# A change to a kernel

A Trainium2 kernel in Tile. Each change is traced through the code before it is run; then its result is given, and at the end why.

## The inputs

From the reference program:

~~~python
D_MODEL = 1024
BATCH = 1
SEQ = 512
DEPTH = 2
DEC_BATCH = 1
DEC_SEQ = 256
PAST_LEN = 128
N_MIXERS = 2
N_ATTN_LAYERS = (DEPTH + 1) // 2
N_FNET_LAYERS = DEPTH // 2
DA_HEADS = 8
DA_HEAD_DIM = D_MODEL // DA_HEADS // 2
ROPE_THETA = 10000.0
Q_BLOCK = 128
FNET_GROUPS = 4
FNET_GROUP_DIM = D_MODEL // FNET_GROUPS
MEM_TOKENS = 256
XA_HEADS = 4
XA_HEAD_DIM = D_MODEL // XA_HEADS
D_FF = 2816
CONV_WIDTH = 3
NORM_EPS = 1e-6
SUBLN_EPS = 1e-5
kernel_name = "hybrid_diffattn_fnet_encoder"
_drawn_inputs = setup_inputs
def setup_inputs(seed: int = 0) -> dict:
    key = jax.random.key(seed)
    ks = jax.random.split(key, 28)
    D, F = D_MODEL, D_FF
    def w(k, shape, fan_in):
        return jax.random.normal(k, shape, jnp.float32) * (fan_in ** -0.5)
    def gain(k, shape):
        return 1.0 + 0.05 * jax.random.normal(k, shape, jnp.float32)
    return {
        "x_prompt": jax.random.normal(ks[0], (BATCH, SEQ, D), jnp.float32),
        "x_sample": jax.random.normal(ks[1], (DEC_BATCH, DEC_SEQ, D), jnp.float32),
        "mem_prompt": jax.random.normal(ks[2], (BATCH, MEM_TOKENS, D), jnp.float32),
        "mem_sample": jax.random.normal(ks[3], (DEC_BATCH, MEM_TOKENS, D), jnp.float32),
        "norm_mix_g": gain(ks[4], (DEPTH, D)),
        "norm_xattn_g": gain(ks[5], (DEPTH, D)),
        "norm_mem_g": gain(ks[6], (DEPTH, D)),
        "norm_ffn_g": gain(ks[7], (DEPTH, D)),
        "final_norm_g": gain(ks[8], (D,)),
        "attn_w_qkv": w(ks[9], (N_ATTN_LAYERS, D, 3 * D), D),
        "attn_lambda_q1": 0.1 * jax.random.normal(ks[10], (N_ATTN_LAYERS, DA_HEAD_DIM), jnp.float32),
        "attn_lambda_k1": 0.1 * jax.random.normal(ks[11], (N_ATTN_LAYERS, DA_HEAD_DIM), jnp.float32),
        "attn_lambda_q2": 0.1 * jax.random.normal(ks[12], (N_ATTN_LAYERS, DA_HEAD_DIM), jnp.float32),
        "attn_lambda_k2": 0.1 * jax.random.normal(ks[13], (N_ATTN_LAYERS, DA_HEAD_DIM), jnp.float32),
        "attn_subln_g": gain(ks[14], (N_ATTN_LAYERS, 2 * DA_HEAD_DIM)),
        "attn_w_o": w(ks[15], (N_ATTN_LAYERS, D, D), D),
        "fnet_w_in": w(ks[16], (N_FNET_LAYERS, D, D), D),
        "fnet_w_out": w(ks[17], (N_FNET_LAYERS, D, D), D),
        "xattn_w_q": w(ks[18], (DEPTH, D, D), D),
        "xattn_w_kv": w(ks[19], (DEPTH, D, 2 * D), D),
        "xattn_w_o": w(ks[20], (DEPTH, D, D), D),
        "ffn_w_up": w(ks[21], (DEPTH, D, 2 * F), D),
        "ffn_conv_w": w(ks[22], (DEPTH, CONV_WIDTH, F), CONV_WIDTH),
        "ffn_conv_b": 0.02 * jax.random.normal(ks[23], (DEPTH, F), jnp.float32),
        "ffn_w_down": w(ks[24], (DEPTH, F, D), F),
    }
def setup_inputs(seed=0):
    import zlib
    import numpy as np
    out = dict(_drawn_inputs(seed))
    spreads = {}
    factors = {'norm_xattn_g': 8.0, 'norm_mem_g': 6.307, 'attn_lambda_q1': 8.0, 'ffn_conv_b': 4.632}
    for name, (base, spread) in spreads.items():
        noise = np.random.default_rng([zlib.crc32(name.encode()), seed]).standard_normal(out[name].shape)
        drawn = base * np.exp(spread * noise) if base else spread * noise
        out[name] = __import__('jax').numpy.asarray(drawn.astype(out[name].dtype))
    for name, factor in factors.items():
        out[name] = (out[name] * factor).astype(out[name].dtype)
    return out
~~~

## The kernel

This version passes the check below. Parts that the changes do not touch are left out, as marked.

~~~python
import math
from contextlib import ExitStack, contextmanager
import concourse.bass as bass
import concourse.tile as tile
from concourse import mybir
from concourse.masks import make_identity
from concourse._compat import with_exitstack
F32 = mybir.dt.float32
F32R = mybir.dt.float32r
AF = mybir.ActivationFunctionType
ALU = mybir.AluOpType
AX = mybir.AxisListType
PSUM = bass.MemoryType.PSUM
P = 128
D = 1024
KC = D // P
SP_, SS_ = 512, 256
T = SP_ + SS_
M = 512
GROUPS = ((0, SP_), (SP_, SS_))
NTC = T // P
DFF = 2816
NFF = DFF // P
DA_HEADS = 8
XA_HEADS = 4
FG = 4
EPS = 1e-6
SUB_EPS = 1e-5
LAMBDA_INIT = 0.8 - 0.6 * math.exp(-0.3 * 0)
FF_BLOCKS = ((0, 6), (6, 12), (12, 17), (17, 22))
V_MIX, V_XAT, V_MEM, V_FFN = 0, 16, 32, 48
V_FIN = 64
V_SUB = 72
V_CW = 73
V_CB = V_CW + 2 * 3 * NFF
NVEC = V_CB + 2 * NFF
@with_exitstack
def trunk_kernel(ctx: ExitStack, tc: tile.TileContext, a: dict):
    nc = tc.nc
    f32 = lambda ap: ap.bitcast(F32)
    def move(out, in_):
        nc.sync.dma_start(out=f32(out), in_=f32(in_))
    cpool = ctx.enter_context(tc.tile_pool(name="cpool", bufs=1))
    wpool = ctx.enter_context(tc.tile_pool(name="wpool", bufs=1))
    pages = ctx.enter_context(tc.tile_pool(name="pages", bufs=1))
    small = ctx.enter_context(tc.tile_pool(name="small", bufs=1))
    ident = cpool.tile([P, P], F32, name="ident")
    make_identity(nc, ident)
    ones = cpool.tile([P, 1], F32, name="ones")
    nc.vector.memset(ones, 1.0)
    mhalf = cpool.tile([P, 4], F32, name="mhalf")
    nc.vector.memset(mhalf, -0.5)
    vec = cpool.tile([P, NVEC], F32, name="vec")
    nc.sync.dma_start(out=vec, in_=a["vec"])
    def col(c, n=1):
        return vec[:, c:c + n]
    def dram(name, shape):
        return tc.dram_tile(shape, F32, name=name)
    q_scr = dram("q_scr", [DA_HEADS, 2, 2, 64, T])
    k_scr = dram("k_scr", [DA_HEADS, 2, 2, 64, T])
    v_scr = dram("v_scr", [2, NTC, P, D])
    xk_scr = [dram(f"xk_scr{i}", [2, KC, P, M]) for i in range(2)]
    xv_scr = [dram(f"xv_scr{i}", [2, 4, P, D]) for i in range(2)]
    x_scr = {n: tc.dram_tile([KC, P, T], F32, name=f"x_scr{n}") for n in (1, 3, 4)}
    @contextmanager
    def banks(name, **counts):
        with tc.tile_pool(name=f"ps_{name}", bufs=1, space=PSUM, reuse_waits="tile") as pool:
            phase.append((pool, counts))
            yield
            phase.pop()
    phase = []
    def bank(tag, name):
        pool, counts = phase[-1]
        return pool.tile([P, 512], F32, tag=tag, name=name, bufs=counts[tag])
    def psg(name):
        return bank("g", name)
    def pss(name):
        return bank("s", name)
    def page(which, name):
        return pages.tile([P, T], F32R, tag=which, name=name, bufs=16)
    def load_w(src, k, n, name, pool_l=False):
        raw = wpool.tile([P, k, n], F32, tag="raw", name=f"r_{name}", bufs=2)
        nc.sync.dma_start(out=raw, in_=src)
        hi = wpool.tile([P, k, n], F32R, tag="whi", name=f"h_{name}", bufs=3)
        nc.scalar.copy(out=hi, in_=raw)
        lo = wpool.tile([P, k, n], F32R, tag="wlo", name=f"l_{name}", bufs=3)
        eng = nc.gpsimd if pool_l else nc.vector
        eng.tensor_tensor(out=lo, in0=raw, in1=f32(hi), op=ALU.subtract)
        return hi, lo
    def mm3(ps, w, x, first, last):
        (wh, wl), (xh, xl) = w, x
        nc.tensor.matmul(out=ps, lhsT=wh, rhs=xh, start=first, stop=False)
        nc.tensor.matmul(out=ps, lhsT=wh, rhs=xl, start=False, stop=False)
        nc.tensor.matmul(out=ps, lhsT=wl, rhs=xh, start=False, stop=last)
    def gemm(ps, w, acts, sl):
        n = len(acts)
        for kc in range(n):
            mm3(ps, (w[0][:, kc, :], w[1][:, kc, :]),
                (acts[kc][0][:, sl], acts[kc][1][:, sl]), kc == 0, kc == n - 1)
    def split(hi, lo, src):
        nc.scalar.copy(out=hi, in_=src)
        nc.vector.tensor_tensor(out=lo, in0=src, in1=f32(hi), op=ALU.subtract)
    def scaled_split(hi, lo, src, g):
        nc.scalar.activation(hi, src, AF.Copy, scale=g)
        nc.vector.scalar_tensor_tensor(out=lo, in0=src, scalar=g, in1=f32(hi),
                                       op0=ALU.mult, op1=ALU.subtract)
    class Stats:
        def __init__(self, name, width=T):
            self.name = name
            self.acc = small.tile([P, T], F32, tag="acc", name=f"acc_{name}", bufs=1)
            self.seen = set()
            self.rs = small.tile([P, NTC], F32, tag="rs", name=f"rs_{name}", bufs=3)
            self.n = 0
        def add(self, src, off, n):
            self.n += 1
            sl = slice(off, off + n)
            if off not in self.seen:
                self.seen.add(off)
                nc.scalar.activation(self.acc[:, sl], src, AF.Square)
                return
            sq = small.tile([P, 512], F32, tag="sq", name=f"sq_{self.name}{self.n}", bufs=2)
            nc.scalar.activation(sq[:, :n], src, AF.Square)
            nc.gpsimd.tensor_tensor(out=self.acc[:, sl], in0=self.acc[:, sl], in1=sq[:, :n],
                                    op=ALU.add)
        def finish(self, groups=GROUPS):
            for off, n in groups:
                j0, nj = off // P, n // P
                rstd(self.rs[:, j0:j0 + nj], self.acc, off, nj, D, EPS, f"{self.name}{off}")
            return self.rs
    def rstd(out, sq, off, nj, dim, eps, name):
        pt = pss(f"pt_{name}")
        for j in range(nj):
            nc.tensor.matmul(out=pt[:, j:j + 1], lhsT=sq[:, off + j * P:off + (j + 1) * P],
                             rhs=ones, start=True, stop=True)
        ms = small.tile([P, 4], F32, tag="ms", name=f"ms_{name}", bufs=4)
        nc.vector.tensor_scalar(out=ms[:, :nj], in0=pt[:, :nj], scalar1=1.0 / dim, scalar2=eps,
                                op0=ALU.mult, op1=ALU.add)
        nc.gpsimd.tensor_tensor(out=out, in0=ms[:, :nj], in1=mhalf[:, :nj], op=ALU.pow)
    def bcast_rows(ps, rs, nj):
        for j in range(nj):
            nc.tensor.transpose(out=ps[:, j * P:(j + 1) * P],
                                in_=rs[:, j:j + 1].broadcast_to([P, P]), identity=ident)
    def bcast_all(rs, pool, name, groups=GROUPS, tag="rbc", bufs=1, width=T):
        rb = pool.tile([P, width], F32, tag=tag, name=name, bufs=bufs)
        for off, n in groups:
            pb = pss(f"pb_{name}{off}")
            bcast_rows(pb, rs[:, off // P:(off + n) // P], n // P)
            nc.scalar.copy(out=rb[:, off:off + n], in_=pb[:, :n])
        return rb
    def new_acts(which, name):
        return [(page(which, f"{name}h{c}"), page(which, f"{name}l{c}")) for c in range(KC)]
    def mem_prepare(pool, layer, rbc_m):
        acts = []
        for c in range(KC):
            t = pool.tile([P, M], F32, tag="m5", name=f"mt{layer}_{c}", bufs=3)
            nc.sync.dma_start(out=t, in_=a["memT"][:, c, :])
            nc.vector.scalar_tensor_tensor(out=t, in0=t, scalar=col(V_MEM + 8 * layer + c),
                                           in1=rbc_m, op0=ALU.mult, op1=ALU.mult)
            hi = pool.tile([P, M], F32R, tag="mnh", name=f"mnh{layer}_{c}", bufs=KC)
            lo = pool.tile([P, M], F32R, tag="mnl", name=f"mnl{layer}_{c}", bufs=KC)
            nc.scalar.copy(out=hi, in_=t)
            nc.gpsimd.tensor_tensor(out=lo, in0=t, in1=f32(hi), op=ALU.subtract)
            acts.append((hi, lo))
        return acts
    def spill(pool, tag, bufs, ps, dst_hi, dst_lo, name, scale=None):
        n = ps.shape[-1]
        hi = pool.tile([P, 512], F32, tag=tag, name=f"sph_{name}", bufs=bufs)[:, :n].bitcast(F32R)
        lo = pool.tile([P, 512], F32, tag=tag, name=f"spl_{name}", bufs=bufs)[:, :n].bitcast(F32R)
        if scale is None:
            split(hi, lo, ps)
        else:
            scaled_split(hi, lo, ps, scale)
        move(dst_hi, hi)
        move(dst_lo, lo)
    def mem_kv(pool, layer, acts):
        for n in range(KC):
            w = load_w(a["xk"][layer, n], KC, P, f"xk{layer}_{n}", True)
            ps = psg(f"xk{layer}_{n}")
            gemm(ps, w, acts, slice(0, M))
            spill(pool, "m5", 3, ps, xk_scr[layer][0, n], xk_scr[layer][1, n], f"k{layer}_{n}")
        for cb in range(4):
            w2 = [load_w(a["xv"][layer, cb, h], 4, 256, f"xv{layer}_{cb}{h}", True) for h in range(2)]
            for mc in range(4):
                ps = psg(f"xv{layer}_{cb}{mc}")
                token_major(ps[:, :256], acts, mc, w2)
                cs = slice(cb * 256, (cb + 1) * 256)
                spill(pool, "m5", 3, ps[:, :256], xv_scr[layer][0, mc, :, cs], xv_scr[layer][1, mc, :, cs],
                      f"v{layer}_{cb}{mc}")
    def token_major(ps, acts, tcn, w2):
        ts = slice(tcn * P, (tcn + 1) * P)
        for kc in range(KC):
            wh, wl = w2[kc // 4]
            xh, xl = acts[kc]
            nc.tensor.matmul(out=ps, lhsT=xh[:, ts], rhs=wh[:, kc % 4, :], start=kc == 0, stop=False)
            nc.tensor.matmul(out=ps, lhsT=xh[:, ts], rhs=wl[:, kc % 4, :], start=False, stop=False)
            nc.tensor.matmul(out=ps, lhsT=xl[:, ts], rhs=wh[:, kc % 4, :], start=False,
                             stop=kc == KC - 1)
    def residual(pool_x, wname, acts, x_src, x_dst, out_name, tag, bufs, each, w_src=None):
        tiles = []
        for n in range(KC):
            w = load_w(a[wname][n] if w_src is None else w_src(n), KC, P, f"{out_name}w{n}")
            xo = pool_x.tile([P, T], F32, tag="xo", name=f"{out_name}o{n}", bufs=2)
            nc.sync.dma_start(out=xo, in_=x_src[n] if not callable(x_src) else x_src(n))
            xn = pool_x.tile([P, T], F32, tag=tag, name=f"{out_name}x{n}", bufs=bufs)
            for off, ln in GROUPS:
                sl = slice(off, off + ln)
                ps = psg(f"{out_name}{n}_{off}")
                gemm(ps[:, :ln], w, acts, sl)
                nc.vector.tensor_tensor(out=xn[:, sl], in0=ps[:, :ln], in1=xo[:, sl], op=ALU.add)
                each(n, xn, off, ln)
            if x_dst is not None:
                nc.sync.dma_start(out=x_dst[n], in_=xn)
            tiles.append(xn)
        return tiles
    def feed(stats, acts, gcol):
        def each(n, xn, off, ln):
            sl = slice(off, off + ln)
            scaled_split(acts[n][0][:, sl], acts[n][1][:, sl], xn[:, sl], col(gcol + n))
            stats.add(xn[:, sl], off, ln)
        return each
    def cross_attention(layer, acts, rs, pq, po):
        with tc.tile_pool(name=f"xa{layer}", bufs=1, reuse_waits="tile") as pool:
            rs16 = pool.tile([P, NTC], F32, name=f"rs16_{layer}")
# ... lines 224 to 226 left out
            def query(n):
                w = load_w(a["xq"][layer, n], KC, P, f"xq{layer}_{n}")
                for off, ln in GROUPS:
                    sl = slice(off, off + ln)
                    ps = psg(f"xq{layer}_{n}_{off}")
                    gemm(ps[:, :ln], w, acts, sl)
                    split(q[n][0][:, sl], q[n][1][:, sl], ps[:, :ln])
            def load_head(h):
                kt, vt = [], []
                for i in range(2):
                    t = pool.tile([P, 2, M], F32R, tag=f"kt{i}", name=f"kt{layer}_{h}{i}", bufs=2)
                    move(t, xk_scr[layer][i, 2 * h:2 * h + 2].rearrange("c p m -> p c m"))
                    kt.append(t)
                    t = pool.tile([P, 4, 256], F32R, tag=f"vt{i}", name=f"vt{layer}_{h}{i}", bufs=2)
                    move(t, xv_scr[layer][i, :, :, h * 256:(h + 1) * 256].rearrange("c p e -> p c e"))
                    vt.append(t)
                return kt, vt
            def softmax(h, u, kt):
                nm = f"{layer}_{h}{u}"
                m0 = 0 if u < 2 else 256
                sc = bank("c", f"xs{nm}").rearrange("p (c m) -> p c m", c=2)
                for qc in range(2):
                    ts = slice((2 * u + qc) * P, (2 * u + qc + 1) * P)
                    for i in range(2):
                        qh, ql = q[2 * h + i]
                        kh, kl = kt[0][:, i, m0:m0 + 256], kt[1][:, i, m0:m0 + 256]
                        nc.tensor.matmul(out=sc[:, qc], lhsT=qh[:, ts], rhs=kh, start=i == 0, stop=False)
                        nc.tensor.matmul(out=sc[:, qc], lhsT=qh[:, ts], rhs=kl, start=False, stop=False)
                        nc.tensor.matmul(out=sc[:, qc], lhsT=ql[:, ts], rhs=kh, start=False, stop=i == 1)
                mx = pool.tile([P, 2], F32, tag="mx", name=f"mx{nm}", bufs=3)
                nc.vector.reduce_max(out=mx, in_=sc, axis=AX.X)
                nc.vector.scalar_tensor_tensor(out=mx, in0=mx, scalar=-1.0, in1=rs16[:, 2 * u:2 * u + 2],
                                               op0=ALU.mult, op1=ALU.mult)
                p = pool.tile([P, 2, 256], F32, tag="p", name=f"p{nm}", bufs=3)
                sm = pool.tile([P, 2], F32, tag="sm", name=f"sm{nm}", bufs=3)
                for qc in range(2):
                    nc.scalar.activation(p[:, qc], sc[:, qc], AF.Exp, bias=mx[:, qc:qc + 1],
                                         scale=rs16[:, 2 * u + qc:2 * u + qc + 1],
                                         accum_out=sm[:, qc:qc + 1])
                nc.vector.reciprocal(out=sm, in_=sm)
                for qc in range(2):
                    nc.vector.tensor_scalar(out=p[:, qc], in0=p[:, qc], scalar1=sm[:, qc:qc + 1],
                                            scalar2=None, op0=ALU.mult)
                return p
            def values(h, u, p, vt):
                nm = f"{layer}_{h}{u}"
                tp = pss(f"xt{nm}").rearrange("p (c m) -> p c m", c=2)
                for mc in range(2):
                    for qc in range(2):
                        nc.tensor.transpose(out=tp[:, mc, qc * P:(qc + 1) * P],
                                            in_=p[:, qc, mc * P:(mc + 1) * P], identity=ident)
                ph = pool.tile([P, 2, 256], F32R, tag="ph", name=f"ph{nm}", bufs=2)
                pl = pool.tile([P, 2, 256], F32R, tag="pl", name=f"pl{nm}", bufs=2)
                split(ph, pl, tp)
                av = pss(f"xav{nm}").rearrange("p (c m) -> p c m", c=2)
                for ec in range(2):
                    es = slice(ec * P, (ec + 1) * P)
                    for mc in range(2):
                        vc = mc if u < 2 else 2 + mc
                        mm3(av[:, ec], (vt[0][:, vc, es], vt[1][:, vc, es]), (ph[:, mc], pl[:, mc]),
                            mc == 0, mc == 1)
                for ec in range(2):
                    us = slice(u * 256, (u + 1) * 256)
                    split(o[2 * h + ec][0][:, us], o[2 * h + ec][1][:, us], av[:, ec])
# ... lines 291 to 303 left out
    def ffn(layer, pool, acts, rs, xr, ph_page, each_last):
        rbc = bcast_all(rs, pool, f"rbcf{layer}")
        hs_buf = []
        for i in range(2):
            hb = pool.tile([P, T + 3], F32, name=f"hs{layer}{i}")
# ... lines 309 to 311 left out
        for b, (j0, j1) in enumerate(FF_BLOCKS):
            hid = []
            for j in range(j0, j1):
# ... lines 315 to 326 left out
                c1 = pool.tile([P, W1], F32, tag="c1", name=f"c1_{nm}", bufs=2)
                nc.scalar.activation(c1, hs[:, 1:1 + W1], AF.Identity, scale=cw(1),
                                     bias=col(V_CB + layer * NFF + j))
                c2 = pool.tile([P, W1], F32, tag="c2", name=f"c2_{nm}", bufs=1)
                nc.vector.scalar_tensor_tensor(out=c2, in0=hs[:, 0:W1], scalar=cw(0), in1=c1,
                                               op0=ALU.mult, op1=ALU.add)
                c3 = pool.tile([P, W1], F32, tag="c1", name=f"c3_{nm}", bufs=2)
                nc.vector.scalar_tensor_tensor(out=c3, in0=hs[:, 2:2 + W1], scalar=cw(2), in1=c2,
                                               op0=ALU.mult, op1=ALU.add)
                ge = pool.tile([P, W1], F32, tag="ge", name=f"ge_{nm}", bufs=2)
                nc.scalar.activation(ge, c3, AF.Gelu_apprx_tanh)
                h = pool.tile([P, T], F32, tag="h", name=f"h_{nm}", bufs=1)
                gr = pool.tile([P, T], F32, tag="gr", name=f"gr_{nm}", bufs=1)
# ... lines 340 to 362 left out
    nlam = cpool.tile([P, 1], F32, name="nlam")
    gsub = cpool.tile([P, 1], F32, name="gsub")
    nc.vector.tensor_scalar(out=gsub, in0=col(V_SUB), scalar1=1.0 - LAMBDA_INIT, scalar2=None, op0=ALU.mult)
    acts_a = new_acts("pa", "xa")
    with banks("a1", g=4, s=4), tc.tile_pool(name="a1", bufs=1, reuse_waits="tile") as pool:
        st = Stats("x0")
        each = feed(st, acts_a, V_MIX)
        for c in range(KC):
            xc = pool.tile([P, T], F32, tag="xc", name=f"xc{c}", bufs=2)
            nc.sync.dma_start(out=xc, in_=a["xT"][:, c, :])
            for off, ln in GROUPS:
                each(c, xc, off, ln)
        lamv = pool.tile([P, 4, 64], F32, name="lamv")
        nc.sync.dma_start(out=lamv, in_=a["lam"].broadcast_to([P, 4, 64]))
        lprod = pool.tile([P, 2, 64], F32, name="lprod")
        lsum = pool.tile([P, 2], F32, name="lsum")
# ... lines 379 to 383 left out
        cs = pool.tile([P, 2, SP_], F32, name="cs")
        nc.sync.dma_start(out=cs, in_=a["rope"])
        rs0 = st.finish()
        rs8 = cpool.tile([P, NTC], F32, name="rs8")
        nc.vector.tensor_scalar(out=rs8, in0=rs0, scalar1=1.0 / 8.0, scalar2=None, op0=ALU.mult)
        rbc0 = bcast_all(rs0, pool, "rbc0")
        csk = pool.tile([P, 2, T], F32, name="csk")
        for i in range(2):
            for off, ln in GROUPS:
                nc.vector.tensor_tensor(out=csk[:, i, off:off + ln], in0=cs[:, i, :ln],
                                        in1=rbc0[:, off:off + ln], op=ALU.mult)
        for hp in range(4):
            for isk in range(2):
                nm = f"{'k' if isk else 'q'}{hp}"
                wa = load_w(a["qk"][hp, isk, 0], KC, P, f"{nm}a")
                wb = load_w(a["qk"][hp, isk, 1], KC, P, f"{nm}b")
                outs = [[pool.tile([P, T], F32R, tag="rot", name=f"rot{nm}{i}{j}", bufs=4) for j in range(2)]
                        for i in range(2)]
                for off, ln in GROUPS:
                    sl = slice(off, off + ln)
                    pa, pb = psg(f"pa{nm}{off}"), psg(f"pb{nm}{off}")
                    gemm(pa[:, :ln], wa, acts_a, sl)
                    gemm(pb[:, :ln], wb, acts_a, sl)
                    cc, ss = (csk[:, 0, sl], csk[:, 1, sl]) if isk else (cs[:, 0, :ln], cs[:, 1, :ln])
                    for i, (u, v, op) in enumerate(((pa, pb, ALU.subtract), (pb, pa, ALU.add))):
                        t1 = pool.tile([P, 512], F32, tag="t1", name=f"t1{nm}{off}{i}", bufs=2)
                        t2 = pool.tile([P, 512], F32, tag="t2", name=f"t2{nm}{off}{i}", bufs=2)
                        nc.vector.tensor_tensor(out=t1[:, :ln], in0=u[:, :ln], in1=cc, op=ALU.mult)
                        nc.vector.tensor_tensor(out=t2[:, :ln], in0=v[:, :ln], in1=ss, op=ALU.mult)
                        nc.vector.tensor_tensor(out=t1[:, :ln], in0=t1[:, :ln], in1=t2[:, :ln], op=op)
                        split(outs[i][0][:, sl], outs[i][1][:, sl], t1[:, :ln])
                scr = k_scr if isk else q_scr
                for i in range(2):
                    for j in range(2):
                        for hh in range(2):
                            move(scr[2 * hp + hh, j, i], outs[i][j][64 * hh:64 * hh + 64, :])
        for cb in range(4):
            w2 = [load_w(a["v"][cb, h], 4, 256, f"v{cb}{h}") for h in range(2)]
            for tcn in range(NTC):
                ps = psg(f"v{cb}{tcn}")
                token_major(ps[:, :256], acts_a, tcn, w2)
                sl = slice(cb * 256, (cb + 1) * 256)
                spill(pool, "sp", 4, ps[:, :256], v_scr[0, tcn, :, sl], v_scr[1, tcn, :, sl], f"v{cb}{tcn}",
                      scale=rs0[:, tcn:tcn + 1])
    o_a = new_acts("pa", "oa")
    a2_banks = ctx.enter_context(ExitStack())
    a2_banks.enter_context(banks("a2", g=2, c=4, s=2))
    with (tc.tile_pool(name="a2", bufs=1, reuse_waits="tile") as pool,
          tc.tile_pool(name="mpool", bufs=1, reuse_waits="tile") as mpool):
        stm = Stats("mem")
        for c in range(KC):
            raw = mpool.tile([P, M], F32, tag="m5", name=f"mst{c}", bufs=3)
            nc.sync.dma_start(out=raw, in_=a["memT"][:, c, :])
            stm.add(raw, 0, M)
        rsm = stm.finish(((0, M),))
        rbm = bcast_all(rsm, mpool, "rbm", ((0, M),), width=M)
        macts = mem_prepare(mpool, 0, rbm)
        def load_head(h):
            kst, qh_, ql_, vh = [], [], [], []
            for c in range(2):
                t = page("pb", f"kst{h}{c}")
                move(t, k_scr[h].rearrange("j i (r c) t -> c (j i r) t", c=2)[c])
                kst.append(t)
                for j, lst in ((0, qh_), (1, ql_)):
                    t = page("pb", f"qst{h}{c}{j}")
                    for r in range(2):
                        move(t[64 * r:64 * r + 64, :],
                             q_scr[h, j].rearrange("i (r c) t -> c (i r) t", c=2)[c])
                    lst.append(t)
            for j in range(2):
                t = page("pb", f"vh{h}{j}").rearrange("p (c e) -> p c e", c=NTC)
                move(t, v_scr[j, :, :, h * P:(h + 1) * P].rearrange("c p e -> p c e"))
                vh.append(t)
            return kst, qh_, ql_, vh
        def softmax(h, u, qc, kst, qh_, ql_):
            k0, nk = (0, SP_) if u < 2 else (SP_, SS_)
            tq = 2 * u + qc
            nm = f"{h}_{tq}"
            ts = slice(tq * P, (tq + 1) * P)
            p = pool.tile([P, 2, 512], F32, tag="p", name=f"p{nm}", bufs=3)
            mx = pool.tile([P, 2], F32, tag="mx", name=f"mx{nm}", bufs=3)
            sm = pool.tile([P, 2], F32, tag="sm", name=f"sm{nm}", bufs=3)
            scs = []
            for c in range(2):
                sc = bank("c", f"sc{nm}{c}")
                ks = kst[c][:, k0:k0 + nk]
                nc.tensor.matmul(out=sc[:, :nk], lhsT=qh_[c][:, ts], rhs=ks, start=True, stop=False)
                nc.tensor.matmul(out=sc[:, :nk], lhsT=ql_[c][:, ts], rhs=ks, start=False, stop=True)
                nc.vector.reduce_max(out=mx[:, c:c + 1], in_=sc[:, :nk], axis=AX.X)
                scs.append(sc)
            nc.vector.tensor_scalar(out=mx, in0=mx, scalar1=rs8[:, tq:tq + 1], scalar2=-1.0,
                                    op0=ALU.mult, op1=ALU.mult)
            for c in range(2):
                nc.scalar.activation(p[:, c, :nk], scs[c][:, :nk], AF.Exp, bias=mx[:, c:c + 1],
                                     scale=rs8[:, tq:tq + 1], accum_out=sm[:, c:c + 1])
            nc.vector.reciprocal(out=sm, in_=sm)
            nc.vector.tensor_scalar(out=p[:, 1, :nk], in0=p[:, 1, :nk], scalar1=sm[:, 1:2],
                                    scalar2=nlam[:, 0:1], op0=ALU.mult, op1=ALU.mult)
            nc.vector.scalar_tensor_tensor(out=p[:, 0, :nk], in0=p[:, 0, :nk], scalar=sm[:, 0:1],
                                           in1=p[:, 1, :nk], op0=ALU.mult, op1=ALU.add)
            return p
        def transposed(h, u, qc, p, aT):
            nkc = (SP_ if u < 2 else SS_) // P
            tp = pss(f"tp{h}{u}{qc}")
            for kc in range(nkc):
                nc.tensor.transpose(out=tp[:, kc * P:(kc + 1) * P], in_=p[:, 0, kc * P:(kc + 1) * P],
                                    identity=ident)
            qs = slice(qc * P, (qc + 1) * P)
            split(aT[0][:, :nkc, qs], aT[1][:, :nkc, qs],
                  tp[:, :nkc * P].rearrange("p (c q) -> p c q", q=P))
        def values(h, u, aT, vh):
            k0, nkc = (0, SP_ // P) if u < 2 else (SP_ // P, SS_ // P)
            av = pss(f"av{h}{u}")[:, :256]
            for kc in range(nkc):
                mm3(av, (vh[0][:, k0 + kc, :], vh[1][:, k0 + kc, :]), (aT[0][:, kc], aT[1][:, kc]),
                    kc == 0, kc == nkc - 1)
            osb = pool.tile([P, 256], F32, tag="osb", name=f"osb{h}{u}", bufs=2)
            nc.scalar.copy(out=osb, in_=av)
            osq = small.tile([P, 512], F32, tag="sq", name=f"osq{h}{u}", bufs=2)[:, :256]
            nc.scalar.activation(osq, osb, AF.Square)
            return osb, osq
        def sub_norm(h, u, osb, osq):
            ro = pool.tile([P, 2], F32, tag="ro", name=f"ro{h}{u}", bufs=2)
            rstd(ro, osq, 0, 2, P, SUB_EPS, f"o{h}{u}")
            pb = pss(f"rob{h}{u}")
            bcast_rows(pb, ro, 2)
            us = slice(u * 256, (u + 1) * 256)
            nc.vector.scalar_tensor_tensor(out=osb, in0=osb, scalar=gsub[:, 0:1], in1=pb[:, :256],
                                           op0=ALU.mult, op1=ALU.mult)
            split(o_a[h][0][:, us], o_a[h][1][:, us], osb)
        tiles = [(h, u, qc) for h in range(DA_HEADS) for u in range(3) for qc in range(2)]
        heads, ps_, aTs, ovs = {}, {}, {}, {}
        for i in range(len(tiles) + 4):
            if i < len(tiles):
                h, u, qc = tiles[i]
                if h not in heads:
                    heads[h] = load_head(h)
                ps_[i] = softmax(h, u, qc, *heads[h][:3])
            if 1 <= i <= len(tiles):
                h, u, qc = tiles[i - 1]
                if not qc:
                    aTs[h, u] = [pool.tile([P, 4, 256], F32R, tag=f"aT{j}", name=f"aT{h}{u}{j}", bufs=2)
                                 for j in range(2)]
                transposed(h, u, qc, ps_.pop(i - 1), aTs[h, u])
                if qc:
                    ovs[h, u] = values(h, u, aTs.pop((h, u)), heads[h][3])
            if i >= 3 and tiles[min(i - 3, len(tiles) - 1)][2] and i - 3 < len(tiles):
                h, u, _ = tiles[i - 3]
                sub_norm(h, u, *ovs.pop((h, u)))
        mem_kv(mpool, 0, macts)
        mem_kv(mpool, 1, mem_prepare(mpool, 1, rbm))
    st = Stats("x1")
    acts = new_acts("pb", "x1")
    with tc.tile_pool(name="wo_a", bufs=1, reuse_waits="tile") as pool:
        residual(pool, "o", o_a, lambda n: a["xT"][:, n, :], x_scr[1], "oa_", "xn", 2, feed(st, acts, V_XAT))
    rs = st.finish()
    a2_banks.close()
    def attend_and_feed(layer, acts, rs, x_in, p_in, p_alt, make_last):
        with banks(f"xa{layer}", g=4, c=2, s=2):
            o = cross_attention(layer, acts, rs, p_alt, p_in)
            pool = ffn_pools[layer].enter_context(tc.tile_pool(name=f"ffn{layer}", bufs=1, reuse_waits="tile"))
            st = Stats(f"f{layer}")
            acts2 = new_acts(p_alt, f"xf{layer}")
            xr = residual(pool, None, o, x_in, None, f"ob{layer}_", "xr", KC, feed(st, acts2, V_FFN + 8 * layer),
                          w_src=lambda n: a["xo"][layer, n])
            rs = st.finish()
        with ffn_pools[layer], banks(f"ffn{layer}", g=4, s=4):
            each, done = make_last(pool, xr)
            ffn(layer, pool, acts2, rs, xr, p_in, each)
            return done()
    ffn_pools = [ExitStack(), ExitStack()]
    def into_mixer(pool, xr):
        st = Stats("x3")
        acts = new_acts("pa", "x3")
        f = feed(st, acts, V_MIX + 8)
        def each(n, xn, off, ln):
            f(n, xn, off, ln)
            if off:
                nc.sync.dma_start(out=x_scr[3][n], in_=xn)
        return each, lambda: (acts, st.finish())
    acts3, rs3 = attend_and_feed(0, acts, rs, x_scr[1], "pb", "pa", into_mixer)
    f = []
    with banks("fnet", g=4, s=4):
        with tc.tile_pool(name="fnet", bufs=1, reuse_waits="tile") as pool:
            def table(src, shape, name):
                raw_shape = [P] + shape
                hi = pool.tile(raw_shape, F32R, name=f"{name}h")
                lo = pool.tile(raw_shape, F32R, name=f"{name}l")
                for c in range(shape[0]):
                    raw = wpool.tile([P, shape[1]], F32, tag="raw", name=f"{name}r{c}", bufs=2)
                    nc.sync.dma_start(out=raw, in_=src[:, c, :])
                    nc.scalar.copy(out=hi[:, c], in_=raw)
                    nc.vector.tensor_tensor(out=lo[:, c], in0=raw, in1=f32(hi[:, c]), op=ALU.subtract)
                return hi, lo
            NH = 258
# ... lines 579 to 581 left out
            ny = [pool.tile([P, NTC, P], F32R, name=f"ny{j}") for j in range(2)]
            for t in ny:
                nc.gpsimd.memset(f32(t), 0.0)
            nyq = [pool.tile([P, T], F32R, name=f"nyq{j}") for j in range(2)]
            for g in range(FG):
# ... lines 587 to 597 left out
                abh = pool.tile([P, NTC, 256], F32R, tag="abh", name=f"abh{g}", bufs=1)
                abl = pool.tile([P, NTC, 256], F32R, tag="abl", name=f"abl{g}", bufs=1)
# ... lines 600 to 612 left out
                for (off, ln), tabs in zip(GROUPS, seq):
                    sl = slice(off, off + ln)
                    nt = ln // P
                    if ln == SP_:
# ... lines 617 to 624 left out
                        ev = pool.tile([P, NH], F32, tag="ev", name=f"ev{g}", bufs=1)
                        nc.scalar.copy(out=ev, in_=eo[0][:, :NH])
                        src = pool.tile([P, SP_], F32, tag="ft", name=f"ft{g}", bufs=1)
# ... lines 628 to 648 left out
            for (off, ln), tabs in zip(GROUPS, seq):
# ... lines 650 to 656 left out
                if ln == SP_:
                    src = pool.tile([P, SP_], F32, tag="ft", name="nyt", bufs=1)
# ... lines 659 to 668 left out
        with tc.tile_pool(name="wo_d", bufs=1, reuse_waits="tile") as pool:
            residual(pool, "fout", f, x_scr[3], x_scr[4], "fo_", "xn", 2, feed(st4, acts4, V_XAT + 8))
        rs4 = st4.finish()
    def into_output(pool, xr):
        st = Stats("fin")
        def each(n, xn, off, ln):
            st.add(xn[:, off:off + ln], off, ln)
            if n < KC - 1:
                return
            st.finish(((off, ln),))
            pb = pss(f"pbfin{off}")
            bcast_rows(pb, st.rs[:, off // P:(off + ln) // P], ln // P)
            for c in range(KC):
                y = pool.tile([P, 512], F32, tag="y", name=f"y{c}{off}", bufs=2)
                nc.vector.scalar_tensor_tensor(out=y[:, :ln], in0=xr[c][:, off:off + ln], scalar=col(V_FIN + c),
                                               in1=pb[:, :ln], op0=ALU.mult, op1=ALU.mult)
                nc.sync.dma_start(out=a["yT"][:, c, off:off + ln], in_=y[:, :ln])
        return each, lambda: None
    attend_and_feed(1, acts4, rs4, x_scr[4], "pa", "pb", into_output)
def _stationary(np, w):
    k, n = w.shape
    return np.ascontiguousarray(w.reshape(k // P, P, n // P, P).transpose(2, 1, 0, 3))
def _moving(np, w):
    k, n = w.shape
    return np.ascontiguousarray(w.reshape(2, 4, P, n // 256, 256).transpose(3, 0, 2, 1, 4))
def _chunks(np, v):
    return np.ascontiguousarray(v.reshape(-1, P).T)
def _constants(np):
# ... lines 697 to 700 left out
    rope = np.stack([np.tile(np.repeat(t.T, 2, 0), (2, 1)) for t in (np.cos(ang), np.sin(ang))], axis=1)
# ... lines 702 to 711 left out
        scale = 1.0 / np.sqrt(s * 256.0)
# ... lines 713 to 726 left out
    qk = wqkv[:, :2 * D].reshape(D, 2, 4, 2, 2, 2, 32).transpose(0, 2, 1, 5, 3, 6, 4)
# ... lines 728 to 743 left out
def kernel(**inputs):
# ... lines 745 to 749 left out
    for name, v in _layout(np, inputs).items():
        arrays[f"in_{name}"] = v
        args[name] = nc.dram_tensor(f"in_{name}", v.shape, mybir.dt.from_np(v.dtype), kind="ExternalInput").ap()
    args["yT"] = nc.dram_tensor("out_yT", (P, KC, T), F32, kind="ExternalOutput").ap()
# ... lines 754 to 759 left out
~~~

## The check

Each version is built for the chip and then run in the instruction-level simulator with its race detector on. The run must end, and the outputs must be finite and agree with the reference within bounds. A version can fail by a data race, a semaphore race, a deadlock, NaN or inf, wrong values, a read of memory that it has not written, or a refusal by the build. The simulator fills memory that was never written with NaN and refuses most reads of bytes that still belong to an earlier tile. Tile gives a tile its slot at its first write; tiles of one tag take their slots in the order in which the code first writes them, while other ready work may be reordered; a deadlock over slots is found when the kernel is built.

## Change 1, to the kernel above

~~~diff
--- before.py
+++ after.py
@@ -58,6 +58,7 @@
         return tc.dram_tile(shape, F32, name=name)
     q_scr = dram("q_scr", [DA_HEADS, 2, 2, 64, T])
     k_scr = dram("k_scr", [DA_HEADS, 2, 2, 64, T])
+    o_scr = dram("o_scr", [DA_HEADS // 2, 2, P, T])
     v_scr = dram("v_scr", [2, NTC, P, D])
     xk_scr = [dram(f"xk_scr{i}", [2, KC, P, M]) for i in range(2)]
     xv_scr = [dram(f"xv_scr{i}", [2, 4, P, D]) for i in range(2)]
@@ -133,8 +134,12 @@
             nc.tensor.matmul(out=pt[:, j:j + 1], lhsT=sq[:, off + j * P:off + (j + 1) * P],
                              rhs=ones, start=True, stop=True)
         ms = small.tile([P, 4], F32, tag="ms", name=f"ms_{name}", bufs=4)
-        nc.vector.tensor_scalar(out=ms[:, :nj], in0=pt[:, :nj], scalar1=1.0 / dim, scalar2=eps,
-                                op0=ALU.mult, op1=ALU.add)
+        if isinstance(eps, float):
+            nc.vector.tensor_scalar(out=ms[:, :nj], in0=pt[:, :nj], scalar1=1.0 / dim, scalar2=eps,
+                                    op0=ALU.mult, op1=ALU.add)
+        else:
+            nc.vector.scalar_tensor_tensor(out=ms[:, :nj], in0=pt[:, :nj], scalar=1.0 / dim, in1=eps,
+                                           op0=ALU.mult, op1=ALU.add)
         nc.gpsimd.tensor_tensor(out=out, in0=ms[:, :nj], in1=mhalf[:, :nj], op=ALU.pow)
     def bcast_rows(ps, rs, nj):
         for j in range(nj):
@@ -152,7 +157,7 @@
     def mem_prepare(pool, layer, rbc_m):
         acts = []
         for c in range(KC):
-            t = pool.tile([P, M], F32, tag="m5", name=f"mt{layer}_{c}", bufs=3)
+            t = pool.tile([P, M], F32, tag="m5", name=f"mt{layer}_{c}", bufs=2)
             nc.sync.dma_start(out=t, in_=a["memT"][:, c, :])
             nc.vector.scalar_tensor_tensor(out=t, in0=t, scalar=col(V_MEM + 8 * layer + c),
                                            in1=rbc_m, op0=ALU.mult, op1=ALU.mult)
@@ -177,14 +182,14 @@
             w = load_w(a["xk"][layer, n], KC, P, f"xk{layer}_{n}", True)
             ps = psg(f"xk{layer}_{n}")
             gemm(ps, w, acts, slice(0, M))
-            spill(pool, "m5", 3, ps, xk_scr[layer][0, n], xk_scr[layer][1, n], f"k{layer}_{n}")
+            spill(pool, "m5", 2, ps, xk_scr[layer][0, n], xk_scr[layer][1, n], f"k{layer}_{n}")
         for cb in range(4):
             w2 = [load_w(a["xv"][layer, cb, h], 4, 256, f"xv{layer}_{cb}{h}", True) for h in range(2)]
             for mc in range(4):
                 ps = psg(f"xv{layer}_{cb}{mc}")
                 token_major(ps[:, :256], acts, mc, w2)
                 cs = slice(cb * 256, (cb + 1) * 256)
-                spill(pool, "m5", 3, ps[:, :256], xv_scr[layer][0, mc, :, cs], xv_scr[layer][1, mc, :, cs],
+                spill(pool, "m5", 2, ps[:, :256], xv_scr[layer][0, mc, :, cs], xv_scr[layer][1, mc, :, cs],
                       f"v{layer}_{cb}{mc}")
     def token_major(ps, acts, tcn, w2):
         ts = slice(tcn * P, (tcn + 1) * P)
@@ -364,17 +369,20 @@
     gsub = cpool.tile([P, 1], F32, name="gsub")
     nc.vector.tensor_scalar(out=gsub, in0=col(V_SUB), scalar1=1.0 - LAMBDA_INIT, scalar2=None, op0=ALU.mult)
     acts_a = new_acts("pa", "xa")
-    with banks("a1", g=4, s=4), tc.tile_pool(name="a1", bufs=1, reuse_waits="tile") as pool:
+    a_banks, a1 = ExitStack(), ExitStack()
+    a_banks.enter_context(banks("a", g=3, c=3, s=2))
+    with tc.tile_pool(name="a2", bufs=1, reuse_waits="tile") as pool2:
+        pool = a1.enter_context(tc.tile_pool(name="a1", bufs=1, reuse_waits="tile"))
         st = Stats("x0")
         each = feed(st, acts_a, V_MIX)
         for c in range(KC):
-            xc = pool.tile([P, T], F32, tag="xc", name=f"xc{c}", bufs=2)
+            xc = f32(pool.tile([P, T], F32R, tag="rot", name=f"xc{c}", bufs=4))
             nc.sync.dma_start(out=xc, in_=a["xT"][:, c, :])
             for off, ln in GROUPS:
                 each(c, xc, off, ln)
-        lamv = pool.tile([P, 4, 64], F32, name="lamv")
+        lamv = pool.tile([P, 512], F32, tag="t1", name="lamv", bufs=2)[:, :256].rearrange("p (k d) -> p k d", k=4)
         nc.sync.dma_start(out=lamv, in_=a["lam"].broadcast_to([P, 4, 64]))
-        lprod = pool.tile([P, 2, 64], F32, name="lprod")
+        lprod = pool.tile([P, 512], F32, tag="t2", name="lprod", bufs=2)[:, :128].rearrange("p (k d) -> p k d", k=2)
         lsum = pool.tile([P, 2], F32, name="lsum")
         nc.vector.tensor_tensor(out=lprod, in0=lamv[:, 0:2], in1=lamv[:, 2:4], op=ALU.mult)
         nc.vector.reduce_sum(out=lsum, in_=lprod, axis=AX.X)
@@ -386,58 +394,58 @@
         rs0 = st.finish()
         rs8 = cpool.tile([P, NTC], F32, name="rs8")
         nc.vector.tensor_scalar(out=rs8, in0=rs0, scalar1=1.0 / 8.0, scalar2=None, op0=ALU.mult)
-        rbc0 = bcast_all(rs0, pool, "rbc0")
+        rbc0 = bcast_all(rs0, pool, "rbc0", tag="rot", bufs=4)
         csk = pool.tile([P, 2, T], F32, name="csk")
         for i in range(2):
             for off, ln in GROUPS:
                 nc.vector.tensor_tensor(out=csk[:, i, off:off + ln], in0=cs[:, i, :ln],
                                         in1=rbc0[:, off:off + ln], op=ALU.mult)
-        for hp in range(4):
-            for isk in range(2):
-                nm = f"{'k' if isk else 'q'}{hp}"
-                wa = load_w(a["qk"][hp, isk, 0], KC, P, f"{nm}a")
-                wb = load_w(a["qk"][hp, isk, 1], KC, P, f"{nm}b")
-                outs = [[pool.tile([P, T], F32R, tag="rot", name=f"rot{nm}{i}{j}", bufs=4) for j in range(2)]
-                        for i in range(2)]
-                for off, ln in GROUPS:
-                    sl = slice(off, off + ln)
-                    pa, pb = psg(f"pa{nm}{off}"), psg(f"pb{nm}{off}")
-                    gemm(pa[:, :ln], wa, acts_a, sl)
-                    gemm(pb[:, :ln], wb, acts_a, sl)
-                    cc, ss = (csk[:, 0, sl], csk[:, 1, sl]) if isk else (cs[:, 0, :ln], cs[:, 1, :ln])
-                    for i, (u, v, op) in enumerate(((pa, pb, ALU.subtract), (pb, pa, ALU.add))):
-                        t1 = pool.tile([P, 512], F32, tag="t1", name=f"t1{nm}{off}{i}", bufs=2)
-                        t2 = pool.tile([P, 512], F32, tag="t2", name=f"t2{nm}{off}{i}", bufs=2)
-                        nc.vector.tensor_tensor(out=t1[:, :ln], in0=u[:, :ln], in1=cc, op=ALU.mult)
-                        nc.vector.tensor_tensor(out=t2[:, :ln], in0=v[:, :ln], in1=ss, op=ALU.mult)
-                        nc.vector.tensor_tensor(out=t1[:, :ln], in0=t1[:, :ln], in1=t2[:, :ln], op=op)
-                        split(outs[i][0][:, sl], outs[i][1][:, sl], t1[:, :ln])
-                scr = k_scr if isk else q_scr
-                for i in range(2):
-                    for j in range(2):
-                        for hh in range(2):
-                            move(scr[2 * hp + hh, j, i], outs[i][j][64 * hh:64 * hh + 64, :])
-        for cb in range(4):
+        def project(hp, isk):
+            nm = f"{'k' if isk else 'q'}{hp}"
+            wa = load_w(a["qk"][hp, isk, 0], KC, P, f"{nm}a")
+            wb = load_w(a["qk"][hp, isk, 1], KC, P, f"{nm}b")
+            outs = [[pool.tile([P, T], F32R, tag="rot", name=f"rot{nm}{i}{j}", bufs=4) for j in range(2)]
+                    for i in range(2)]
+            for off, ln in GROUPS:
+                sl = slice(off, off + ln)
+                pa, pb = psg(f"pa{nm}{off}"), psg(f"pb{nm}{off}")
+                gemm(pa[:, :ln], wa, acts_a, sl)
+                gemm(pb[:, :ln], wb, acts_a, sl)
+                cc, ss = (csk[:, 0, sl], csk[:, 1, sl]) if isk else (cs[:, 0, :ln], cs[:, 1, :ln])
+                for i, (u, v, op) in enumerate(((pa, pb, ALU.subtract), (pb, pa, ALU.add))):
+                    t1 = pool.tile([P, 512], F32, tag="t1", name=f"t1{nm}{off}{i}", bufs=2)
+                    t2 = pool.tile([P, 512], F32, tag="t2", name=f"t2{nm}{off}{i}", bufs=2)
+                    nc.vector.tensor_tensor(out=t1[:, :ln], in0=u[:, :ln], in1=cc, op=ALU.mult)
+                    nc.vector.tensor_tensor(out=t2[:, :ln], in0=v[:, :ln], in1=ss, op=ALU.mult)
+                    nc.vector.tensor_tensor(out=t1[:, :ln], in0=t1[:, :ln], in1=t2[:, :ln], op=op)
+                    split(outs[i][0][:, sl], outs[i][1][:, sl], t1[:, :ln])
+            scr = k_scr if isk else q_scr
+            for i in range(2):
+                for j in range(2):
+                    for hh in range(2):
+                        move(scr[2 * hp + hh, j, i], outs[i][j][64 * hh:64 * hh + 64, :])
+        def project_v(cb):
             w2 = [load_w(a["v"][cb, h], 4, 256, f"v{cb}{h}") for h in range(2)]
             for tcn in range(NTC):
                 ps = psg(f"v{cb}{tcn}")
                 token_major(ps[:, :256], acts_a, tcn, w2)
                 sl = slice(cb * 256, (cb + 1) * 256)
-                spill(pool, "sp", 4, ps[:, :256], v_scr[0, tcn, :, sl], v_scr[1, tcn, :, sl], f"v{cb}{tcn}",
+                spill(pool, "sp", 3, ps[:, :256], v_scr[0, tcn, :, sl], v_scr[1, tcn, :, sl], f"v{cb}{tcn}",
                       scale=rs0[:, tcn:tcn + 1])
-    o_a = new_acts("pa", "oa")
-    a2_banks = ctx.enter_context(ExitStack())
-    a2_banks.enter_context(banks("a2", g=2, c=4, s=2))
-    with (tc.tile_pool(name="a2", bufs=1, reuse_waits="tile") as pool,
-          tc.tile_pool(name="mpool", bufs=1, reuse_waits="tile") as mpool):
+        project(0, 0)
+        project(0, 1)
+        project_v(0)
+        project(1, 0)
+        project(1, 1)
+        for cb in range(1, 4):
+            project_v(cb)
         stm = Stats("mem")
         for c in range(KC):
-            raw = mpool.tile([P, M], F32, tag="m5", name=f"mst{c}", bufs=3)
+            raw = pool.tile([P, M], F32, tag="sp", name=f"mst{c}", bufs=3)
             nc.sync.dma_start(out=raw, in_=a["memT"][:, c, :])
             stm.add(raw, 0, M)
         rsm = stm.finish(((0, M),))
-        rbm = bcast_all(rsm, mpool, "rbm", ((0, M),), width=M)
-        macts = mem_prepare(mpool, 0, rbm)
+        o_a = []
         def load_head(h):
             kst, qh_, ql_, vh = [], [], [], []
             for c in range(2):
@@ -455,14 +463,14 @@
                 move(t, v_scr[j, :, :, h * P:(h + 1) * P].rearrange("c p e -> p c e"))
                 vh.append(t)
             return kst, qh_, ql_, vh
-        def softmax(h, u, qc, kst, qh_, ql_):
+        def softmax(h, u, qc, sm, kst, qh_, ql_):
             k0, nk = (0, SP_) if u < 2 else (SP_, SS_)
             tq = 2 * u + qc
             nm = f"{h}_{tq}"
             ts = slice(tq * P, (tq + 1) * P)
-            p = pool.tile([P, 2, 512], F32, tag="p", name=f"p{nm}", bufs=3)
-            mx = pool.tile([P, 2], F32, tag="mx", name=f"mx{nm}", bufs=3)
-            sm = pool.tile([P, 2], F32, tag="sm", name=f"sm{nm}", bufs=3)
+            p = pool2.tile([P, 2, 512], F32, tag="p", name=f"p{nm}", bufs=3)
+            mx = pool2.tile([P, 2], F32, tag="mx", name=f"mx{nm}", bufs=3)
+            rt = pool2.tile([P, 1], F32, tag="rt", name=f"rt{nm}", bufs=3)
             scs = []
             for c in range(2):
                 sc = bank("c", f"sc{nm}{c}")
@@ -475,12 +483,12 @@
                                     op0=ALU.mult, op1=ALU.mult)
             for c in range(2):
                 nc.scalar.activation(p[:, c, :nk], scs[c][:, :nk], AF.Exp, bias=mx[:, c:c + 1],
-                                     scale=rs8[:, tq:tq + 1], accum_out=sm[:, c:c + 1])
-            nc.vector.reciprocal(out=sm, in_=sm)
-            nc.vector.tensor_scalar(out=p[:, 1, :nk], in0=p[:, 1, :nk], scalar1=sm[:, 1:2],
-                                    scalar2=nlam[:, 0:1], op0=ALU.mult, op1=ALU.mult)
-            nc.vector.scalar_tensor_tensor(out=p[:, 0, :nk], in0=p[:, 0, :nk], scalar=sm[:, 0:1],
-                                           in1=p[:, 1, :nk], op0=ALU.mult, op1=ALU.add)
+                                     scale=rs8[:, tq:tq + 1], accum_out=sm[:, c, qc:qc + 1])
+            nc.vector.reciprocal(out=rt, in_=sm[:, 1, qc:qc + 1])
+            nc.vector.tensor_scalar(out=rt, in0=rt, scalar1=sm[:, 0, qc:qc + 1], scalar2=nlam[:, 0:1],
+                                    op0=ALU.mult, op1=ALU.mult)
+            nc.vector.scalar_tensor_tensor(out=p[:, 0, :nk], in0=p[:, 1, :nk], scalar=rt[:, 0:1],
+                                           in1=p[:, 0, :nk], op0=ALU.mult, op1=ALU.add)
             return p
         def transposed(h, u, qc, p, aT):
             nkc = (SP_ if u < 2 else SS_) // P
@@ -497,47 +505,70 @@
             for kc in range(nkc):
                 mm3(av, (vh[0][:, k0 + kc, :], vh[1][:, k0 + kc, :]), (aT[0][:, kc], aT[1][:, kc]),
                     kc == 0, kc == nkc - 1)
-            osb = pool.tile([P, 256], F32, tag="osb", name=f"osb{h}{u}", bufs=2)
+            osb = pool2.tile([P, 256], F32, tag="osb", name=f"osb{h}{u}", bufs=2)
             nc.scalar.copy(out=osb, in_=av)
             osq = small.tile([P, 512], F32, tag="sq", name=f"osq{h}{u}", bufs=2)[:, :256]
             nc.scalar.activation(osq, osb, AF.Square)
             return osb, osq
-        def sub_norm(h, u, osb, osq):
-            ro = pool.tile([P, 2], F32, tag="ro", name=f"ro{h}{u}", bufs=2)
-            rstd(ro, osq, 0, 2, P, SUB_EPS, f"o{h}{u}")
+        def sub_norm(h, u, sm, osb, osq):
+            ro = pool2.tile([P, 2], F32, tag="ro", name=f"ro{h}{u}", bufs=2)
+            e = pool2.tile([P, 2], F32, tag="e", name=f"e{h}{u}", bufs=2)
+            nc.vector.scalar_tensor_tensor(out=e, in0=sm[:, 0], scalar=SUB_EPS, in1=sm[:, 0],
+                                           op0=ALU.mult, op1=ALU.mult)
+            rstd(ro, osq, 0, 2, P, e, f"o{h}{u}")
             pb = pss(f"rob{h}{u}")
             bcast_rows(pb, ro, 2)
             us = slice(u * 256, (u + 1) * 256)
             nc.vector.scalar_tensor_tensor(out=osb, in0=osb, scalar=gsub[:, 0:1], in1=pb[:, :256],
                                            op0=ALU.mult, op1=ALU.mult)
-            split(o_a[h][0][:, us], o_a[h][1][:, us], osb)
+            if h >= DA_HEADS // 2:
+                split(o_a[h][0][:, us], o_a[h][1][:, us], osb)
+                return
+            parts = [pool2.tile([P, 256], F32R, tag="ot", name=f"ot{h}{u}{j}", bufs=4) for j in range(2)]
+            split(*parts, osb)
+            for j in range(2):
+                move(o_scr[h, j][:, us], parts[j])
         tiles = [(h, u, qc) for h in range(DA_HEADS) for u in range(3) for qc in range(2)]
-        heads, ps_, aTs, ovs = {}, {}, {}, {}
-        for i in range(len(tiles) + 4):
+        heads, ps_, aTs, ovs, sums = {}, {}, {}, {}, {}
+        for i in range(len(tiles) + 3):
             if i < len(tiles):
                 h, u, qc = tiles[i]
                 if h not in heads:
+                    if h in (2, 4):
+                        project(h // 2 + 1, 0)
+                        project(h // 2 + 1, 1)
+                    if h == 4:
+                        a1.close()
+                        o_a.extend(new_acts("pa", "oa"))
+                        for hh in range(4):
+                            for j in range(2):
+                                move(o_a[hh][j], o_scr[hh, j])
                     heads[h] = load_head(h)
-                ps_[i] = softmax(h, u, qc, *heads[h][:3])
+                if not qc:
+                    sums[h, u] = pool2.tile([P, 2, 2], F32, tag="sm", name=f"sm{h}{u}", bufs=4)
+                ps_[i] = softmax(h, u, qc, sums[h, u], *heads[h][:3])
             if 1 <= i <= len(tiles):
                 h, u, qc = tiles[i - 1]
                 if not qc:
-                    aTs[h, u] = [pool.tile([P, 4, 256], F32R, tag=f"aT{j}", name=f"aT{h}{u}{j}", bufs=2)
+                    aTs[h, u] = [pool2.tile([P, 4, 256], F32R, tag=f"aT{j}", name=f"aT{h}{u}{j}", bufs=2)
                                  for j in range(2)]
                 transposed(h, u, qc, ps_.pop(i - 1), aTs[h, u])
                 if qc:
                     ovs[h, u] = values(h, u, aTs.pop((h, u)), heads[h][3])
-            if i >= 3 and tiles[min(i - 3, len(tiles) - 1)][2] and i - 3 < len(tiles):
+            if 3 <= i and tiles[i - 3][2]:
                 h, u, _ = tiles[i - 3]
-                sub_norm(h, u, *ovs.pop((h, u)))
-        mem_kv(mpool, 0, macts)
-        mem_kv(mpool, 1, mem_prepare(mpool, 1, rbm))
+                sub_norm(h, u, sums.pop((h, u)), *ovs.pop((h, u)))
+        with tc.tile_pool(name="mpool", bufs=1, reuse_waits="tile") as mpool:
+            for layer in range(2):
+                rbm = pss(f"rbm{layer}")
+                bcast_rows(rbm, rsm, M // P)
+                mem_kv(mpool, layer, mem_prepare(mpool, layer, rbm))
     st = Stats("x1")
     acts = new_acts("pb", "x1")
     with tc.tile_pool(name="wo_a", bufs=1, reuse_waits="tile") as pool:
         residual(pool, "o", o_a, lambda n: a["xT"][:, n, :], x_scr[1], "oa_", "xn", 2, feed(st, acts, V_XAT))
     rs = st.finish()
-    a2_banks.close()
+    a_banks.close()
     def attend_and_feed(layer, acts, rs, x_in, p_in, p_alt, make_last):
         with banks(f"xa{layer}", g=4, c=2, s=2):
             o = cross_attention(layer, acts, rs, p_alt, p_in)
~~~

### Trace

1. The hunks in order.
   - `o_scr` is added, a DRAM tile `[4, 2, P, T]`.
   - `rstd` accepts a tile as `eps`, and then uses `scalar_tensor_tensor` over PSUM `pt` and SBUF `eps`.
   - Tag `m5` goes from 3 to 2 slots in `mem_prepare` and `spill`.
   - Phases a1 and a2 merge: PSUM `g=3, c=3, s=2`. Pool `a2` opens first and `a1` above it.
   - `xc` and `rbc0` move to tag `rot`, `lamv` to `t1`, `lprod` to `t2`. Tag `sp` has 3 slots, and the memory rows use it too.
   - The projections become `project` and `project_v`, called partly inside the head loop.
   - `softmax` leaves the numerator unnormalised. The sums go to `sm[P,2,2]`, and `sub_norm` scales epsilon by them.
   - Heads 0..3 are written to `o_scr` through tag `ot`. At `h == 4`, `a1` closes, `o_a` is made in `pa`, and `o_scr` is read back.
   - The pipeline loop is `range(len(tiles) + 3)`.
   - `rbm` becomes a PSUM bank, and `mpool` opens after the loop.

2. SBUF space, in bytes per partition, with each tile padded to 32 bytes.
   - `pages`: 32·3072 = 98304. `wpool`: (2+3+3)·4096 = 32768.
   - `small`: acc 3072, sq 4096, rs 96, ms 128 = 7392.
   - `cpool`: ident 512, vec 1024 and five small ones 160 = 1696. Base total: 140160.
   - `a2`: p 12288, aT0 and aT1 16384, osb 2048, ot 4096, and mx 96, rt 96, ro 64, e 64, sm 128 = 35264.
   - `a1`: rot 12288, t1 4096, t2 4096, cs 4096, csk 6144, sp 6144, lsum 32 = 36896.
   - The sum is 212320. The Trainium skill gives about 208 KiB usable, about 212,800. It fits by about 500 bytes on the printed lines. The lines left out around `lsum` may hold more and are not guessed.
   - `mpool` after `a1` closes: 2·2048 + 16·2048 = 36864, inside the space `a1` gave up.

3. PSUM: 3+3+2 = 8 banks of 2 KiB, all eight. Does `softmax` need more than three `c` banks at once? It holds two per tile, and they are read by its own two `Exp` activations, so the next tile gets one bank at once and a second when the first is released. `project` takes two `g` banks per group, and its readers follow directly. These close.

4. Slots of two in `m5`: `spill` first writes `hi`, then `lo`, and reads both in two moves. Two slots hold the pair, and the next pair waits only for these moves. `mem_prepare` needs one `t` at a time. No wait depends on a later tile.

5. `rbm = pss(...)` holds one of two `s` banks through `mem_prepare`. Its readers are the eight `scalar_tensor_tensor` calls, with `in0=t` in SBUF and `in1=rbm` in PSUM. The Trainium skill allows a VectorE instruction one tensor input from PSUM, so the operand is legal. `mem_kv` uses only `g`. The `rsm` tile takes one of three `rs` slots; `rs0`, `rsm` and "x1" are three tiles. That closes.

6. New operands. In `rstd`, `pt` is PSUM and `e` is SBUF, one PSUM input again. The GpSimd `pow` reads `ms` and `mhalf`, both SBUF. `rt` reads `sm[:, 0, qc]`, which the `c = 0` activation's `accum_out` wrote, and `e` reads `sm[:, 0]`, both columns written by qc 0 and 1. `sm` is made at qc 0 and dropped at the sub-norm three steps after qc 1, so about three are live against 4 slots.

7. Arithmetic: `p0 + p1·(s0·nlam/s1)` is s0 times the old result. The mean square grows by s0², and epsilon becomes `SUB_EPS·s0·s0`, so the norm cancels s0. The values agree.

8. Is each q/k scratch written before a head reads it? `project(0,·)` and `project(1,·)` come first and fill heads 0..3. At h = 2, `project(2,·)` fills 4 and 5; at h = 4, `project(3,·)` fills 6 and 7. All four `project_v` calls precede the loop. Each `load_head` is issued after its writer.

9. Reuse of `pa`: `new_acts("pa", "oa")` needs the 16 pages of `acts_a`. The last reader is `project(3, 1)`, called just above `a1.close()`. Nothing later reads `acts_a`, so the new tiles wait on earlier work only.

10. Is `o_scr` complete when it is read back? `tiles` has 48 entries, with index 6h + 2u + qc. The read sits in the first block of the iteration where h = 4 first appears: i = 24.
    - Writes come from `sub_norm`, in the last block, by `if 3 <= i and tiles[i - 3][2]`, so tile k is normalised at i = k + 3.
    - First trips: tile 1 (head 0, u 0) at i = 4; tile 3 at i = 6; tile 5 at i = 8.
    - Head 2's last, tile 17, at i = 20. Head 3, u 0 is tile 19, at i = 22. These precede i = 24.
    - Head 3, u 1 is tile 21, at i = 24, but in the third block, below the read.
    - Head 3, u 2 is tile 23, at i = 26.

11. So at i = 24 the loop `for hh in range(4): for j in range(2): move(o_a[hh][j], o_scr[hh, j])` reads all 768 columns of `o_scr[3, 0]` and `o_scr[3, 1]`, where only columns 0..255 have been written. Could Tile put the later writes ahead of the read? It tracks dependencies in trace order, so the read comes first, and the later `move(o_scr[h, j][:, us], parts[j])` is a write after a read that waits for it. Does some other line fill `o_a[3]`? `if h >= DA_HEADS // 2:` sends only heads 4..7 straight to `o_a`, and head 3 returns through `o_scr` alone. No line closes it.

12. Consequence: columns 256..767 of `o_a[3]` hold never-written DRAM bytes, which the simulator fills with NaN. `residual(pool, "o", o_a, ...)` multiplies them into every output row for tokens 256..767, so NaN would follow if the read itself were let through. The final trip, i = 50, normalises tile 47 and is in bounds.

13. Weighing: space is tight but adds up, and slots, banks and operands close. The read-back of `o_scr[3]` is certain on every schedule, because program order itself places it before two of its three writers. The forecast is a failure by reading memory never written, met first at that DMA; the same fault showing up as NaN is the less likely label.

Verdict before the run: it reads memory that it has not written, or goes out of bounds (chance of passing: 3 in 100).

### Result

The version produced NaN or inf.

~~~text
NonfiniteError: o_scr_82 has 65536 nan elements, 66.66666666666666%
~~~

## Trying a fix

Steps 10 and 11 found this fault. The 65536 NaN elements of `o_scr_82` are 128 partitions times columns 256..767 of one `[P, T]` plane, 66.67% of 98304, as they find for `o_scr[3, j]`. The repair must place the read-back after the last head 3 write, at i = 26.

~~~diff
--- before.py
+++ after.py
@@ -541,7 +541,4 @@
                         a1.close()
                         o_a.extend(new_acts("pa", "oa"))
-                        for hh in range(4):
-                            for j in range(2):
-                                move(o_a[hh][j], o_scr[hh, j])
                     heads[h] = load_head(h)
                 if not qc:
@@ -559,4 +556,8 @@
                 h, u, _ = tiles[i - 3]
                 sub_norm(h, u, sums.pop((h, u)), *ovs.pop((h, u)))
+                if (h, u) == (3, 2):
+                    for hh in range(4):
+                        for j in range(2):
+                            move(o_a[hh][j], o_scr[hh, j])
         with tc.tile_pool(name="mpool", bufs=1, reuse_waits="tile") as mpool:
             for layer in range(2):
~~~

At i = 26 all three column ranges of heads 0..3 have been written, and Tile makes each read wait for those moves. The `pa` pages are first written for heads 0..3 there and for head 4 at i = 28, so their order holds and `acts_a` is finished. No slot or byte is added. The remaining risk is a later fault that the stopped run hid, in `mpool`, the PSUM `rbm` or the scaled epsilon; all three trace as sound. Chance of passing: 88 in 100.

The patched version passed the check.

The run confirms the move of the read-back; the patched version was not run on a chip. It cures the fault: each read now follows the writes it needs and waits for them. The loads for heads 0 to 2 move later in the trace with it, though they did not need to, as their writes are traced by i = 20. The forecast's points on `mpool`, `rbm` and epsilon held in the simulator, though no run tested those hunks alone.

## Why change 1 failed

The deciding rule is Tile's: dependencies are kept in trace order, so a write traced after a read waits behind it and cannot supply its data. Before the change each `sub_norm` split straight into `o_a[h]`, with no read-back inside the loop. A chip would be harmed too, because `o_a[3]` would take whatever DRAM held for tokens 256 to 767. Change 1 was not run on a chip.

The trace in hindsight. The forecast was right about the cause, and steps 10 and 11 decided it. The verdict's label missed: step 13 held "the same fault showing up as NaN" to be less likely, yet the check reported NaN. Step 12's consequence in `residual` was not reached as a message, since the one reported names `o_scr` itself.

The patched version keeps the other hunks, so in the simulator the two-slot `m5`, the PSUM counts, the reuse of `pa` and the SBUF space held together. Step 2's total still rests on printed lines only. No second fault showed.

To carry over. When a software-pipelined loop in Tile writes results that another line reads back, compute the iteration of the last write to the bytes that each read takes, including the stage lag, and check that the read is traced after it.
